# A change to a kernel

A Trainium2 kernel in raw Bass. Each change is traced through the code before it is run; then its result is given, and at the end why.

## The inputs

From the reference program:

~~~python
D_MODEL = 2048
BATCH = 1
SEQ = 256
DEPTH = 1
MEM_LEN = 256
GRID_W = 64
N_MIXERS = 4
GROUP_W = D_MODEL // N_MIXERS
ML_HEADS = 4
ML_DH = GROUP_W // ML_HEADS
ML_CHUNK = 64
ML_CONV = 3
HG_HEADS = 4
HG_DK = GROUP_W // HG_HEADS
HG_CHUNK = 16
FN_GROUPS = 4
FN_CH = GROUP_W // FN_GROUPS
NA_HEADS = 8
NA_DH = GROUP_W // NA_HEADS
NA_KH = 8
NA_KW = 16
XA_HEADS = 4
XA_DH = D_MODEL // XA_HEADS
MOE_GROUPS = 4
MOE_PER_GROUP = 8
MOE_EXPERTS = MOE_GROUPS * MOE_PER_GROUP
MOE_TOPK = 2
MOE_FF = D_MODEL // 4
MOE_BLOCK = 128
EPS = 1e-6
F32 = jnp.float32
IN_SIZES = (GROUP_W, GROUP_W, GROUP_W, GROUP_W, 4 * ML_HEADS,
            GROUP_W, GROUP_W, GROUP_W, GROUP_W, GROUP_W,
            GROUP_W,
            GROUP_W, GROUP_W, GROUP_W)
IN_W = 13 * GROUP_W + 4 * ML_HEADS
kernel_name = 'hybrid_parallel_heads_hmoe_encoder'
_drawn_inputs = setup_inputs
def setup_inputs(seed: int = 0) -> dict:
    key = jax.random.key(seed)
    ks = jax.random.split(key, 24)
    nrm = lambda k, shape, scale: jax.random.normal(k, shape, F32) * scale
    gain = lambda k, shape: 1.0 + 0.02 * jax.random.normal(k, shape, F32)
    gate_base = jnp.tile(jnp.concatenate([jnp.zeros((ML_HEADS,), F32), jnp.linspace(3.0, 6.0, ML_HEADS, dtype=F32)]), 2)
    dsc = D_MODEL ** -0.5
    return {
        'x': nrm(ks[0], (BATCH, SEQ, D_MODEL), 1.0),
        'mem': nrm(ks[1], (BATCH, MEM_LEN, D_MODEL), 1.0),
        'norm_mix': gain(ks[2], (DEPTH, D_MODEL)),
        'norm_cross': gain(ks[3], (DEPTH, D_MODEL)),
        'norm_ffn': gain(ks[4], (DEPTH, D_MODEL)),
        'norm_final': gain(ks[5], (D_MODEL,)),
        'norm_mem': gain(ks[6], (D_MODEL,)),
        'w_in': nrm(ks[7], (DEPTH, D_MODEL, IN_W), dsc),
        'mlstm_conv': nrm(ks[8], (DEPTH, ML_CONV, 2 * GROUP_W), ML_CONV ** -0.5),
        'mlstm_gate_bias': gate_base[None, :] + nrm(ks[9], (DEPTH, 4 * ML_HEADS), 0.1),
        'hgrn_lower_bound': nrm(ks[10], (DEPTH, GROUP_W), 0.1),
        'na_rpb': nrm(ks[11], (DEPTH, NA_HEADS, 2 * NA_KH - 1, 2 * NA_KW - 1), 0.05),
        'group_gain': gain(ks[12], (DEPTH, D_MODEL)),
        'w_out': nrm(ks[13], (DEPTH, D_MODEL, D_MODEL), dsc),
        'xa_wq': nrm(ks[14], (DEPTH, D_MODEL, D_MODEL), dsc),
        'xa_wk': nrm(ks[15], (DEPTH, D_MODEL, D_MODEL), dsc),
        'xa_wv': nrm(ks[16], (DEPTH, D_MODEL, D_MODEL), dsc),
        'xa_wo': nrm(ks[17], (DEPTH, D_MODEL, D_MODEL), dsc),
        'moe_router_group': nrm(ks[18], (DEPTH, D_MODEL, MOE_GROUPS), dsc),
        'moe_router_expert': nrm(ks[19], (DEPTH, D_MODEL, MOE_EXPERTS), dsc),
        'moe_w1': nrm(ks[20], (DEPTH, MOE_EXPERTS, D_MODEL, MOE_FF), dsc),
        'moe_w3': nrm(ks[21], (DEPTH, MOE_EXPERTS, D_MODEL, MOE_FF), dsc),
        'moe_w2': nrm(ks[22], (DEPTH, MOE_EXPERTS, MOE_FF, D_MODEL), MOE_FF ** -0.5),
    }
def setup_inputs(seed=0):
    import zlib
    import numpy as np
    out = dict(_drawn_inputs(seed))
    spreads = {}
    factors = {'norm_cross': 8.0, 'norm_final': 7.543, 'norm_mem': 8.0, 'na_rpb': 2.695, 'norm_ffn': 8.0}
    for name, (base, spread) in spreads.items():
        noise = np.random.default_rng([zlib.crc32(name.encode()), seed]).standard_normal(out[name].shape)
        drawn = base * np.exp(spread * noise) if base else spread * noise
        out[name] = jnp.asarray(drawn.astype(out[name].dtype))
    for name, factor in factors.items():
        out[name] = (out[name] * factor).astype(out[name].dtype)
    return out
~~~

## The kernel

This version passes the check below. Parts that the changes do not touch are left out, as marked.

~~~python
from contextlib import ExitStack
import numpy as np
import concourse.bass as bass
from concourse import mybir
ALU = mybir.AluOpType
ACT = mybir.ActivationFunctionType
AX = mybir.AxisListType
F32 = mybir.dt.float32
I32 = mybir.dt.int32
U32 = mybir.dt.uint32
U8 = mybir.dt.uint8
F32R = mybir.dt.float32r
# ... lines 13 to 19 left out
CH = 4
# ... lines 21 to 23 left out
NE = 32
NG = 4
PG = NE // NG
ECH = 4
RING_E = 3 * ECH
EB = 64
OVK = -(-(T - EB) // EB)
OVB = 2 * T // EB
# ... lines 32 to 51 left out
HG_LEVELS = 8
# ... lines 53 to 82 left out
    before = (c[:, None] < c[None, :]) * 1.0
# ... lines 84 to 101 left out
def flat(v):
    if len(v.shape) == 3:
        return v.rearrange("p a b -> p (a b)")
    return v.rearrange("p a b c -> p (a b c)")
# ... lines 106 to 109 left out
def program(nc, ins, out, dbg=None):
    dbg = dbg or {}
    with ExitStack() as ctx:
# ... lines 113 to 122 left out
        table = sb("table", [1, 128], I32)
        diag = sb("diag", [P, NT, P])
        stack = sb("stack", [P, EB])
# ... lines 126 to 128 left out
        ps = ctx.enter_context(nc.psum_tensor("ps", [P, 8, 512], F32))
# ... lines 130 to 190 left out
        xsT = arena(16, KT, SLOTS + EB)
# ... lines 192 to 197 left out
        onesm = arena(99.5, P)
        xe = [arena(88, KT, EB), arena(92, KT, EB)]
        wrow = arena(96, SLOTS + EB)
        sg, sgw = arena(98.5, ECH, EB), arena(200, ECH, EB)
        hT = arena(201, ECH, EB)
# ... lines 203 to 207 left out
        before, ones, iota, iotap = (routec[:, 0:P], routec[:, P:2 * P], routec[:, 2 * P:2 * P + SLOTS],
                                     routec[:, 2 * P + SLOTS:])
# ... lines 210 to 218 left out
        hit01, hit, slots = small(NT, 2 * NE), small(NT, NE), small(NT, NE)
# ... lines 220 to 222 left out
        n_first, n_over, st_first, st_over, st_gap, blocks, blk_in, rtmp = [small(NE) for _ in range(8)]
# ... lines 224 to 226 left out
        pm, ov_rhs = small(1), small(3, OVB)
        b_at, b_end, b_ok = small(NE + OVB), small(NE + OVB), small(NE + OVB)
# ... lines 229 to 241 left out
        S = {}
        for n in ["x_half0", "x_half1", "x_in", "mem_in", "eye_in", "rows_in", "cmix_in", "cdft_in", "cmask_in", "wg_in", "gbias_in",
# ... lines 244 to 253 left out
                  "r_pe", "r_dve", "r_act", "g_pe", "g_act", "g_dve", "row_pe", "row_act", "tab_dve",
                  "stack_dve", "xe_dve", "up_used0", "up_used1", "dn_used", "ev_g", "ev_u", "sum_g", "sum_u", "e_sg", "e_h",
                  "e_w",
                  "ev_hi", "ev_lo", "pick_one", "pick_all", "c_pe", "c_add", "h_done", "fin_dve"]:
# ... lines 258 to 280 left out
        def _(sp):
# ... lines 282 to 338 left out
            sp.wait_ge(S["g_pe"], 10)
            sp.dma_start(fgain, ins["norm_final"].rearrange("(a d) -> a d", a=1).to_broadcast([P, D])).then_inc(S["fgain_in"], 16)
            with sp.Fori(6, NE) as e:
                load_expert(e, e)
            sp.wait_ge(S["tab_dve"], 2)
            nov = sp.value_load(table[0:1, 96:97], min_val=0, max_val=OVB)
            with sp.Fori(0, OVB) as b:
                with sp.If(b < nov):
                    e = sp.value_load(table[0:1, bass.ds(b + 32, 1)], min_val=0, max_val=NE - 1)
                    load_expert(e, b + NE)
# ... lines 349 to 353 left out
        def _(pool):
            nc.gpsimd.memset(gone, 1.0).then_inc(S["pool_step"], 1)
            nc.gpsimd.memset(buf["mv"][:, :, :, P:P + 1], 1.0).then_inc(S["pool_step"], 1)
            for s in range(2 * HG_LEVELS):
                w, half = s // HG_LEVELS, 1 << (s % HG_LEVELS)
                u = 0 if w == 0 else 1
                cut = lambda x: flat(x).rearrange("p (b u t) -> p b u t", u=2, t=half)[:, :, u, :]
# ... lines 361 to 383 left out
        def _(pe):
            mm = nc.tensor.matmul
            def turn(n, src, scales, part=range(KT // 2)):
                for kk in part:
# ... lines 388 to 390 left out
                    for u in range(2):
                        for j in range(NT):
                            k = 2 * kk + u
                            if scales is None:
# ... lines 395 to 398 left out
            def turn_split(n, src, scales, part=range(KT // 2)):
                for kk in part:
# ... lines 401 to 405 left out
                    for u in range(2):
                        for j in range(NT):
                            k = 2 * kk + u
                            if scales is None:
# ... lines 410 to 420 left out
            def dense_split(g, feature_major, act, part=range(NCH)):
                b0 = 2 * (g % 2)
                a_hi, a_lo = act
                for i in part:
# ... lines 425 to 428 left out
                    for c in range(CH):
                        k, half = i * CH + c, 2 * n_split + c // 2
                        if c % 2 == 0:
                            pe.wait_ge(S["w_lo"], half + 1)
                        hi, lo = hi_ring[half % 4][:, c % 2, :], w_lo[i][:, c, :]
# ... lines 434 to 655 left out
                if hd >= 2:
                    pe.wait_ge(S["xs_oa"], hd - 1)
                    pe.wait_ge(S["xs_od"], hd - 1)
                for c in range(NH):
                    for s in range(NT):
                        last = mm(bank(2 * (hd % 2) + c // 2, 2, T)[:, c % 2, :], v[:, s, (4 * hd + c) * P:(4 * hd + c + 1) * P],
                                  xpt[hd][:, s, :], start=(s == 0), stop=(s == NT - 1))
                last.then_inc(S["xs_o"], 1)
            for n in range(1, 4):
                dense_split(G_WQ + n, True, split[G_WQ])
                if n >= 2:
                    xa_turn(n - 2)
                xa_scores(n - 1)
            xa_scores(3)
            xa_values(0)
            xa_turn(2)
            xa_values(1)
            xa_turn(3)
            xa_values(2)
            xa_values(3)
            pe.wait_ge(S["xs_oa"], XA_H)
            pe.wait_ge(S["xs_od"], XA_H)
            def logits(n):
                pe.wait_ge(S["tp_act"], n + 1)
                pe.wait_ge(S["tp_dve"], n + 1)
                if n == 0:
                    pe.wait_ge(S["wr_in"], 32)
                for k in range(4 * n, 4 * n + 4):
                    for j in range(NT):
                        last = mm(bank(6, NT, 36)[:, j, :], xT[:, k, j * P:(j + 1) * P], wr[:, k, :], start=(k == 0 and j == 0),
                                  stop=(k == KT - 1), skip_group_check=True)
                if n == 3:
                    last.then_inc(S["r_pe"], 1)
            for n in range(4):
                dense_split(G_XO + n, False, split[G_XO], part=[0])
                if n >= 1:
                    group_turned(G_XO, n - 1, turn, 0)
                dense_split(G_XO + n, False, split[G_XO], part=[1])
                if n >= 1:
                    logits(n - 1)
                dense_split(G_XO + n, False, split[G_XO], part=[2, 3])
            group_turned(G_XO, 3, turn, 0)
            logits(3)
            pe.wait_ge(S["route_in"], 16)
            pe.wait_ge(S["r_dve"], 1)
            o_ = bank(7, 3, NE)
            mm(o_[:, 0, :], before, hit[:, 0, :], start=True, stop=True)
            mm(o_[:, 1, :], before, hit[:, 1, :], start=True, stop=False)
            mm(o_[:, 1, :], ones, hit[:, 0, :], start=False, stop=True)
            mm(o_[:, 2, :], ones, hit[:, 0, :], start=True, stop=False)
            mm(o_[:, 2, :], ones, hit[:, 1, :], start=False, stop=True).then_inc(S["r_pe"], 1)
            def gather(t, b, at):
                for c in range(4):
                    for j in range(NT):
                        last = mm(ps[:, at, c * P:(c + 1) * P], hx[:, j, (4 * b + c) * P:(4 * b + c + 1) * P], sel[:, j, t * P:(t + 1) * P],
                                  start=(j == 0), stop=(j == NT - 1))
                return last
            pe.wait_ge(S["hx_act"], NT)
            pe.wait_ge(S["sel_dve"], 1)
            for b in range(4):
                gather(0, b, 4 + b).then_inc(S["g_pe"], 1)
# ... lines 717 to 723 stand in the diff
                last.then_inc(S["g_pe"], 1)
            def slot_rows():
                pe.wait_ge(S["g_act"], 4)
                for k in range(2):
                    for j in range(NT):
                        mm(ps[:, 5, (2 * k + j) * P:(2 * k + j + 1) * P], slot01[:, j, k:k + 1].to_broadcast([P, P]), ident[:], start=True, stop=True)
                pe.wait_ge(S["selg_dve"], 1)
                for j in range(NT):
# ... lines 732 to 738 stand in the diff
                elif i == 0:
                    if m == 0:
                        pe.wait_ge(S["xe_dve"], n)
                    if not (isinstance(n, int) and n == 0):
                        pe.wait_ge(S["ev_g" if m == 0 else "ev_u"], n)
                pe.wait_ge(s_up[m][i // 2], (n + 1) * 16)
                for c in range(ECH):
                    rows_ = slice(EB * (c % 2), EB * (c % 2 + 1))
                    last = mm(ps[rows_, m, :], xe[par][:, ECH * i + c, :], ring_up[m][i][:, c, :],
                              start=(i == 0 and c < 2), stop=(i == ECH - 1 and c >= 2))
                last.then_inc(S["up_used0" if m == 0 else "up_used1"], 1)
            def sums(n):
                if not (isinstance(n, int) and n == 0):
                    pe.wait_ge(S["e_h"], n)
                for m in range(2):
                    pe.wait_ge(S["ev_g" if m == 0 else "ev_u"], n + 1)
                    for c in range(ECH):
                        last = mm(bank(2 + m, ECH, EB)[:, c, :], up_ev[:, m, c * P:(c + 1) * P], stack[:], start=True, stop=True)
                    last.then_inc(S["sum_g" if m == 0 else "sum_u"], 1)
            def down(n, i):
                if i == 0:
                    pe.wait_ge(S["e_h"], n + 1)
                    if not (isinstance(n, int) and n == 0):
                        pe.wait_ge(S["ev_hi"], n * 2)
                        pe.wait_ge(S["ev_lo"], n * 2)
                    else:
                        pe.wait_ge(S["row_act"], 2)
                pe.wait_ge(s_dn[i // 2], (n + 1) * 16)
                for b in range(4):
                    last = mm(ps[EB * (b % 2):EB * (b % 2 + 1), 4 + b // 2, :], hT[:, i, :], ring_dn[i][:, b * 512:(b + 1) * 512],
                              start=(i == 0), stop=(i == ECH - 1))
                last.then_inc(S["dn_used"], 1)
            def comb(n, q, par, b0=6, behind=0):
                u, j = q // 2, q % 2
                if q == 0:
                    pe.wait_ge(S["pick_all"], n + 1)
                if j == 0:
                    pe.wait_ge(S["ev_hi"], n * 2 + (u + 1))
                    pe.wait_ge(S["ev_lo"], n * 2 + (u + 1))
                if not (isinstance(n, int) and 4 * n + q <= behind):
                    pe.wait_ge(S["c_add"], n * 4 + (q - behind))
                for part in (d_hi, d_lo):
                    for b in range(2):
                        rows_ = slice(EB * b, EB * (b + 1))
# ... lines 783 to 806 stand in the diff
                sums(n)
                for i in range(ECH):
                    down(n, i)
                for q in range(4):
# ... lines 811 to 829 stand in the diff
                    pe.wait_ge(S["c_add"], b * 4 + 4 * NE)
                    block_n(b + NE, None, 0)
                    finish_n(b + NE, 0)
        @block.scalar
        def _(act):
            fn = nc.scalar.activation
            steps, calls = [0], [0]
            def step(ins_):
                steps[0] += 1
                ins_.then_inc(S["act_step"], 1)
                act.wait_ge(S["act_step"], steps[0])
            def sqrt_table():
                fn(st[:, 60:61], ident[:, 0:1], ACT.Sqrt)
            def squares(src, to=None, halves=()):
                sqrt_table()
                to = flat(ps[:, 0:4, :]) if to is None else to
                for name in halves[:1]:
                    act.wait_ge(S[name], 16)
                step(fn(to, src[:, 0, :], ACT.Square, accum_out=st[:, 0:1]))
                for name in halves[1:]:
                    act.wait_ge(S[name], 16)
                fn(to, src[:, 1, :], ACT.Square, accum_out=st[:, 1:2]).then_inc(S["sq_act"], 1)
            def rsqrt(w):
                calls[0] += 1
                act.wait_ge(S["var_dve"], calls[0])
                fn(st[:, 16:16 + w], st[:, 8:8 + w], ACT.Sqrt).then_inc(S["rs_act"], 1)
            def turned(n, dst, gain, part=range(KT // 2)):
                for kk in part[::2]:
                    act.wait_ge(S["tp_pe"], n * (KT // 2) + kk + 1)
                    for u in range(2):
                        k = 2 * kk + u
                        last = fn(dst[:, k, :], ps[:, 4 + kk % 2, u * T:(u + 1) * T], ACT.Copy, scale=cols[:, gain * KT + k:gain * KT + k + 1])
                    last.then_inc(S["tp_act"], 1)
            def turned_hi(n, dst, gain, part=range(KT // 2)):
                for kk in part:
                    act.wait_ge(S["ts_pe"], n * (KT // 2) + kk + 1)
                    for u in range(2):
                        k = 2 * kk + u
                        last = fn(dst[:, k, :], ps[:, 4 + kk % 4, u * T:(u + 1) * T], ACT.Copy, scale=cols[:, gain * KT + k:gain * KT + k + 1])
                    last.then_inc(S["ts_hi"], 1)
            def high(g, part):
                for i in part:
                    act.wait_ge(s_ring[i], 16 * (g + 1))
                    if g * NCH + i >= 2:
                        act.wait_ge(S["chunk_used"], g * NCH + i - 1)
                    n, hi_ring = split_chunk(g, i)
                    for u in range(2):
                        fn(hi_ring[(2 * n + u) % 4][:], ring_a[i][:, 2 * u:2 * u + 2, :], ACT.Copy).then_inc(S["w_hi"], 1)
            def dense_out(g, dst, scale=1.0):
                act.wait_ge(S["chunk_used"], NCH * (g + 1))
                fn(dst, ps[:, 2 * (g % 2), :] if len(dst.shape) == 2 else bank(2 * (g % 2), NH, P), ACT.Copy, scale=scale).then_inc(S["proj_a"], 1)
            def w_in_out(g, name, fm, _, scale):
                if name == "mv":
                    dst = buf[name][:, 0, :, 0:P]
                elif fm:
                    dst = flat(buf[name][:, 0:2, :])
                else:
                    dst = buf[name][:, 0, :]
                dense_out(g, dst, scale)
                if g == 0:
                    act.wait_ge(S["wg_in"], 16)
                    fn(wg_hi[:], wg, ACT.Copy).then_inc(S["wg_hi"], 1)
                if g == 2:
                    act.wait_ge(S["conv_dve"], 1)
                    fn(flat(buf["q"]), flat(buf["q"]), ACT.Silu).then_inc(S["silu_act"], 1)
                    act.wait_ge(S["conv_dve"], 2)
                    fn(flat(buf["k"]), flat(buf["k"]), ACT.Silu).then_inc(S["silu_act"], 1)
                if g in (3, 4, 8):
# ... lines 898 to 900 left out
                    fn(flat(b_), flat(b_), ACT.Sigmoid if g == 3 else ACT.Silu).then_inc(S["silu_act"], 1)
# ... lines 902 to 909 left out
            squares(x0, flat(ps[:, 4:8, :]), ("x_half0", "x_half1"))
# ... lines 911 to 936 left out
            for g in range(G_IN + 1):
# ... lines 938 to 941 left out
                if g == 1:
                    act.wait_ge(S["mem_in"], 16)
                    act.wait_ge(S["ts_lo"], KT // 2)
                    squares(mem, flat(ps[:, 4:8, :]))
# ... lines 946 to 954 left out
                if g == G_IN - 1:
                    act.wait_ge(S["fn_pe"], 1)
                    fn(fa[:, 0].rearrange("p g c n -> p (g c n)"), flat(ps[:, 4:6, :]), ACT.Copy).then_inc(S["fn_act"], 1)
# ... lines 958 to 963 left out
            gates_f = [flat(buf[name]) for name in ("hff", "hfb")]
            for w in range(2):
                fn(flat(htmp[w]), gates_f[w], ACT.Abs).then_inc(S["hp_act"], 1)
            for w in range(2):
                act.wait_ge(S["hp_act"], w + 1)
                fn(flat(htmp[w]), flat(htmp[w]), ACT.Exp, scale=-1.0).then_inc(S["hp_act"], 1)
            high(G_WK, (1,))
            for w in range(2):
                act.wait_ge(S["hp_act"], w + 3)
                fn(flat(htmp[w]), flat(htmp[w]), ACT.Ln, bias=1.0).then_inc(S["hp_act"], 1)
# ... lines 974 to 976 left out
            for w in range(2):
                act.wait_ge(S["hp_dve"], w + 1)
                fn(gates_f[w], flat(htmp[w]), ACT.Exp).then_inc(S["hp_act"], 1)
# ... lines 980 to 985 left out
            for s in range(2 * HG_LEVELS):
                act.wait_ge(S["h_sub"], s + 1)
                fn(flat(he[s % 2]), flat(he[s % 2]), ACT.Exp).then_inc(S["h_exp"], 1)
                high_of(s + HG_LEAD + 1)
                if (s + HG_LEAD) % NCH == 3:
                    g = G_WK + (s + HG_LEAD) // NCH
                    dense_out(g, flat(kT[:, 4 * (g - G_WK):4 * (g - G_WK) + 2, :]))
# ... lines 993 to 1034 left out
            high(G_WQ, (2, 3))
            squares(h, arena(184, D))
            rsqrt(NT)
            def xa_exp(hd):
                act.wait_ge(S["xs_max"], hd + 1)
                if hd >= 1:
                    act.wait_ge(S["xs_diag"], hd)
                for j in range(NT):
                    fn(xp[hd][:, j, :], bank(4 + hd, NT, T)[:, j, :], ACT.Exp, bias=st[:, 52 + j:53 + j], scale=st[:, 62 + j:63 + j],
                       accum_out=st[:, 54 + j:55 + j]).then_inc(S["xs_p"], 1)
            def xa_turned(hd):
                act.wait_ge(S["xs_t"], hd + 1)
                fn(flat(xpt[hd]), ps[:, 4 + hd, :], ACT.Copy).then_inc(S["xs_tev"], 1)
            def xa_out_hi(hd):
                b0 = 2 * (hd % 2)
                act.wait_ge(S["xs_o"], hd + 1)
                fn(split[G_XO][0][:, 4 * hd:4 * hd + 4, :].rearrange("p c t -> p (c t)"), flat(ps[:, b0:b0 + 2, :]), ACT.Copy).then_inc(S["xs_oa"], 1)
            for n in range(5):
                g = G_WQ + n
                if 1 <= n < 4:
                    high(g, (0, 1))
                if n >= 1:
                    dense_out(g - 1, flat(qT[:, 4 * n - 4:4 * n - 2, :]))
                if n >= 2:
                    xa_exp(n - 2)
                if n >= 3:
                    xa_turned(n - 3)
                if 1 <= n < 4:
                    high(g, (2, 3))
            xa_exp(3)
            xa_out_hi(0)
            xa_turned(2)
            xa_out_hi(1)
            xa_turned(3)
            xa_out_hi(2)
            xa_out_hi(3)
            def part_square(n, j):
                fn(arena(88, 512), h[:, j, GW * n:GW * (n + 1)], ACT.Square, accum_out=st[:, 44 + 4 * j + n:45 + 4 * j + n]).then_inc(S["sq_part"], 1)
            for n in range(5):
                if n < 4:
                    high(G_XO + n, (0, 1))
                if n >= 1:
                    act.wait_ge(S["proj_a"], G_XO + n)
                    act.wait_ge(S["proj_b"], G_XO + n)
                    if n >= 2:
                        act.wait_ge(S["sq_part"], 2 * n - 2)
                    part_square(n - 1, 0)
                    turned(0, xT, 2, part=range(2 * n - 2, 2 * n))
                    act.wait_ge(S["sq_part"], 2 * n - 1)
                    part_square(n - 1, 1)
                if n < 4:
                    high(G_XO + n, (2, 3))
            sqrt_table()
            rsqrt(NT)
            act.wait_ge(S["rms_dve"], 1)
            for j in range(NT):
                fn(hx[:, j, :].rearrange("p (k q) -> p k q", k=KT), h[:, j, :].rearrange("p (q k) -> p k q", k=KT), ACT.Copy,
                   scale=st[:, 40 + j:41 + j]).then_inc(S["hx_act"], 1)
            act.wait_ge(S["r_dve"], 2)
            for j in range(NT):
                step(fn(gexp, logit[:, j, 0:NG], ACT.Exp, bias=negm[:, j:j + 1], scale=st[:, 40 + j:41 + j], accum_out=gsum[:, j:j + 1]))
            act.wait_ge(S["r_dve"], 3)
# ... lines 1097 to 1103 stand in the diff
                last.then_inc(S["g_act"], 1)
            def up_out(n, m):
                act.wait_ge(S["up_used0" if m == 0 else "up_used1"], n * ECH + ECH)
                if not (isinstance(n, int) and n == 0):
                    act.wait_ge(S["sum_g" if m == 0 else "sum_u"], n)
                fn(up_ev[:, m, :].rearrange("p (c q) -> p c q", c=ECH), ps[:, m, :].rearrange("p (q c) -> p c q", c=ECH), ACT.Copy).then_inc(S["ev_g" if m == 0 else "ev_u"], 1)
            def silu(n):
                act.wait_ge(S["sum_g"], n + 1)
                if not (isinstance(n, int) and n == 0):
                    act.wait_ge(S["e_h"], n)
                fn(flat(sg), flat(bank(2, ECH, EB)), ACT.Silu).then_inc(S["e_sg"], 1)
            def down_hi(n, load):
                for i in range(0, ECH, 2):
                    act.wait_ge(S["dn_used"], n * ECH + i + 2)
                    if load is not None:
                        act.dma_start(pair_dn[i // 2], down_chunk(load, i)).then_inc(s_dn[i // 2], 16)
                for u in range(2):
                    if not (isinstance(n, int) and n == 0):
                        act.wait_ge(S["c_pe"], n * 4 - 2 + 2 * u)
                    fn(d_hi[u][:], ps[:, 4 + u, :], ACT.Copy).then_inc(S["ev_hi"], 1)
            def block_n(n, back):
                if back is not None:
                    silu(back)
                if back is not None:
                    down_hi(back, n)
                up_out(n, 0)
                up_out(n, 1)
            def finish_n(n):
                silu(n)
                down_hi(n, None)
            block_n(0, None)
            act.wait_ge(S["row_pe"], 1)
            fn(flat(rows_s), ps[:, 5, :], ACT.Copy).then_inc(S["row_act"], 1)
            act.wait_ge(S["r_dve"], 4)
            fn(wrow[:, 0:SLOTS], ps[:, 4, :], ACT.Copy).then_inc(S["row_act"], 1)
            block_n(1, 0)
            with act.Fori(2, NE) as e:
                block_n(e, e - 1)
            finish_n(NE - 1)
            act.wait_ge(S["tab_dve"], 2)
            nov = act.value_load(table[0:1, 96:97], min_val=0, max_val=OVB)
            with act.Fori(0, OVB) as b:
                with act.If(b < nov):
                    e = act.value_load(table[0:1, bass.ds(b + 32, 1)], min_val=0, max_val=NE - 1)
                    act.wait_ge(S["dn_used"], b * ECH + NE * ECH)
                    for i in range(0, ECH, 2):
                        act.dma_start(pair_dn[i // 2], down_chunk(e, i)).then_inc(s_dn[i // 2], 16)
                    block_n(b + NE, None)
                    finish_n(b + NE)
            for j in range(NT):
                act.wait_ge(S["h_done"], 1)
                fn(arena(104, D), h[:, j, :], ACT.Square, accum_out=st[:, 0:1]).then_inc(S["sq_act"], 1)
                rsqrt(1)
        @block.vector
        def _(dve):
            V = nc.vector
            steps, calls, norms = [0], [0], [0]
            def step(ins_):
                steps[0] += 1
                ins_.then_inc(S["dve_step"], 1)
                dve.wait_ge(S["dve_step"], steps[0])
            def rsqrt(w, inv):
# ... lines 1166 to 1224 left out
            def w_in_out(g, name, fm, _, scale):
                if name == "mv":
                    dst = buf[name][:, 1, :, 0:P]
                elif fm:
                    dst = flat(buf[name][:, 2:4, :])
# ... lines 1230 to 1277 left out
            V.tensor_tensor(stack[:], ident[:, 0:EB], ident[:, EB:2 * EB], ALU.add).then_inc(S["stack_dve"], 1)
# ... lines 1279 to 1286 left out
            def ml_weights(hd):
# ... lines 1288 to 1294 left out
                for w in range(2):
# ... lines 1296 to 1300 left out
                    for a, z, at in cuts:
                        last = V.scalar_tensor_tensor(flat(msw[w][:, a:z, :]), sc[:, at * P:(at + z - a) * P], P ** -0.5,
                                                      flat(mw[w][:, a:z, :]), ALU.mult, ALU.mult)
# ... lines 1304 to 1315 left out
            for g in range(G_IN + 1):
# ... lines 1317 to 1334 left out
                if g == G_IN - 1:
# ... lines 1336 to 1339 left out
                    V.tensor_copy(fa[:, 1].rearrange("p g c n -> p (g c n)"), flat(ps[:, 6:8, :])).then_inc(S["fn_dve"], 1)
# ... lines 1341 to 1353 left out
            for w, name in enumerate(("hff", "hfb")):
                f = flat(buf[name])
                dve.wait_ge(S["hp_act"], w + 5)
                step(V.scalar_tensor_tensor(flat(he[w]), f, 0.0, flat(htmp[w]), ALU.min, ALU.subtract))
                V.tensor_tensor(flat(htmp[w]), flat(he[w]), f, ALU.subtract).then_inc(S["hp_dve"], 1)
# ... lines 1359 to 1368 left out
            V.tensor_tensor(flat(hqk[1]), flat(buf["hff"]), flat(buf["hfb"]), ALU.add).then_inc(S["hp_dve"], 1)
            def halves(x, half):
                vv = flat(x).rearrange("p (b u t) -> p b u t", u=2, t=half)
                return vv[:, :, 0, :], vv[:, :, 1, :]
            def decay(s):
                w, half = s // HG_LEVELS, 1 << (s % HG_LEVELS)
# ... lines 1375 to 1377 left out
                (e0_, e1_), (b0_, b1_) = halves(he[s % 2], half), halves(hb[w], half)
                mid = (b0_[:, :, half - 1:half] if w == 0 else b1_[:, :, 0:1]).to_broadcast(list(b0_.shape))
# ... lines 1380 to 1385 left out
            def queries(s):
                w, half = s // HG_LEVELS, 1 << (s % HG_LEVELS)
# ... lines 1388 to 1391 left out
                V.tensor_tensor(halves(hqk[s % 2], half)[u], halves(he[s % 2], half)[u], halves(buf["hq"], half)[u],
# ... lines 1393 to 1420 left out
            for s in range(2 * HG_LEVELS):
# ... lines 1422 to 1427 left out
                if s >= 1 and (s - 1 + HG_LEAD) % NCH == 3:
                    g = G_WK + (s - 1 + HG_LEAD) // NCH
                    dense_out(g, flat(kT[:, 4 * (g - G_WK) + 2:4 * (g - G_WK) + 4, :]))
# ... lines 1431 to 1512 left out
            def xa_out_lo(hd):
# ... lines 1514 to 1516 left out
                V.tensor_tensor(heads(split[G_XO][1]), flat(ps[:, b0:b0 + 2, :]), heads(split[G_XO][0]).bitcast(F32),
                                ALU.subtract).then_inc(S["xs_od"], 1)
            for n in range(5):
# ... lines 1520 to 1522 left out
                if n >= 1:
                    dense_out(g - 1, flat(qT[:, 4 * n - 2:4 * n, :]))
# ... lines 1525 to 1543 left out
            V.memset(onesm, 1.0)
# ... lines 1545 to 1549 left out
            dve.wait_ge(S["r_pe"], 1)
# ... lines 1551 to 1573 left out
            step(V.tensor_tensor(hit01, iota[:, 0:NE].unsqueeze(1).unsqueeze(1).to_broadcast([P, NT, 2, NE]),
                                 e01.unsqueeze(3).to_broadcast([P, NT, 2, NE]), ALU.is_equal))
            V.tensor_tensor(hit, hit01[:, :, 0, :], hit01[:, :, 1, :], ALU.add).then_inc(S["r_dve"], 1)
            dve.wait_ge(S["r_pe"], 2)
            rank = bank(7, 3, NE)
            count = rank[:, 2, :]
            one32 = ones[:, 0:NE]
            step(V.tensor_scalar(n_first, count, float(EB), None, ALU.min))
            V.tensor_tensor(n_over, count, n_first, ALU.subtract)
            step(V.tensor_tensor_scan(st_first, one32, n_first, 0.0, ALU.mult, ALU.add))
            step(V.tensor_tensor_scan(st_over, one32, n_over, st_first[:, NE - 1:NE], ALU.mult, ALU.add))
            V.tensor_tensor(st_first, st_first, n_first, ALU.subtract)
            step(V.tensor_tensor(st_over, st_over, n_over, ALU.subtract))
            step(V.scalar_tensor_tensor(st_gap, st_over, float(-EB), st_first, ALU.add, ALU.subtract))
            step(V.scalar_tensor_tensor(slots, rank[:, 0:NT, :], float(EB), bc_mid(st_gap, NT), ALU.is_ge, ALU.mult))
            step(V.tensor_tensor(slots, slots, rank[:, 0:NT, :], ALU.add))
            step(V.tensor_tensor(slots, slots, bc_mid(st_first, NT), ALU.add))
            step(V.tensor_tensor(hit01, hit01, slots.unsqueeze(2).to_broadcast([P, NT, 2, NE]), ALU.mult))
# ... lines 1592 to 1599 left out
            def first_tokens(b):
                dve.wait_ge(S["g_pe"], b + 1)
                V.tensor_tensor(xe[0][:, 4 * b:4 * b + 4, :], bank(4 + b, 4, P)[:, :, 0:EB], bc_last(ffn_gain[:, 4 * b:4 * b + 4], EB),
                                ALU.mult).then_inc(S["g_dve"], 1)
            def gathered(t, half):
                dve.wait_ge(S["g_pe"], 2 * t + half + 3)
                for b in range(2):
                    k = 8 * half + 4 * b
                    last = V.tensor_tensor(xsT[:, k:k + 4, t * P:(t + 1) * P], bank(6 + b, 4, P), bc_last(ffn_gain[:, k:k + 4], P), ALU.mult)
                last.then_inc(S["g_dve"], 1)
# ... lines 1610 to 1626 left out
            step(V.tensor_tensor(w1, vdif, w0, ALU.mult))
            first_tokens(2)
            step(weighted(0))
            first_tokens(3)
            weighted(1).then_inc(S["selg_dve"], 1)
            step(V.tensor_scalar(pm, iotap, float(EB), float(-EB), ALU.is_ge, ALU.mult))
            step(V.tensor_tensor(pm, pm, iotap, ALU.add))
            step(V.tensor_scalar(blocks, n_over, 0.0, None, ALU.is_gt))
            for k in range(1, OVK):
                step(V.tensor_scalar(rtmp, n_over, float(k * EB), None, ALU.is_gt))
                step(V.tensor_tensor(blocks, blocks, rtmp, ALU.add))
            step(V.tensor_tensor_scan(blk_in, one32, blocks, 0.0, ALU.mult, ALU.add))
            step(V.tensor_scalar(rtmp, blk_in, iotap, None, ALU.is_le))
            step(V.tensor_reduce(eid, rtmp, AX.X, ALU.add))
            step(V.tensor_scalar(eid, eid, float(NE - 1), None, ALU.min))
            step(V.tensor_tensor(blocks, blk_in, blocks, ALU.subtract))
            step(V.scalar_tensor_tensor(blocks, blocks, float(-EB), st_over, ALU.mult, ALU.add))
            step(V.tensor_scalar(rtmp, iota[:, 0:NE], eid, None, ALU.is_equal))
            step(V.tensor_tensor(rtmp, rtmp, blocks, ALU.mult))
            step(V.tensor_reduce(ost, rtmp, AX.X, ALU.add))
            step(V.scalar_tensor_tensor(ost, iotap, float(EB), ost, ALU.mult, ALU.add))
            step(V.tensor_scalar(ost, ost, float(SLOTS), None, ALU.min))
            step(V.tensor_tensor(st_over, st_over, n_over, ALU.add))
            step(V.tensor_scalar(rtmp, iota[:, 0:NE], eid, None, ALU.is_equal))
            step(V.tensor_tensor(rtmp, rtmp, st_over, ALU.mult))
            step(V.tensor_reduce(oend, rtmp, AX.X, ALU.add))
            for k, col_ in enumerate((eid, ost, oend)):
                last = V.tensor_scalar(ov_rhs[:, k, :], ident[:, 0:OVB], col_, None, ALU.mult)
            last.then_inc(S["r_dve"], 1)
            V.tensor_copy(table[0:1, 0:NE], st_first[0:1, :]).then_inc(S["tab_dve"], 1)
            def start_of(n):
                at = n if isinstance(n, int) else bass.ds(n, 1)
                return dve.value_load(table[0:1, at:at + 1] if isinstance(n, int) else table[0:1, at], min_val=0, max_val=SLOTS)
            def tokens(n, s, par):
                if not (isinstance(n, int) and n <= 1):
                    dve.wait_ge(S["up_used1"], n * ECH - ECH)
                V.tensor_copy(xe[par], xsT[:, :, bass.ds(s, EB)]).then_inc(S["xe_dve"], 1)
            def gating(n, s):
                dve.wait_ge(S["e_sg"], n + 1)
                V.tensor_tensor(sgw, sg, bc_mid(wrow[:, bass.ds(s, EB)], ECH), ALU.mult).then_inc(S["e_w"], 1)
                dve.wait_ge(S["e_w"], n + 1)
                dve.wait_ge(S["sum_u"], n + 1)
                if not (isinstance(n, int) and n == 0):
                    dve.wait_ge(S["dn_used"], n * ECH)
                V.tensor_tensor(flat(hT), flat(bank(3, ECH, EB)), flat(sgw), ALU.mult).then_inc(S["e_h"], 1)
            def picked(n, par):
                at = slice(n, n + 1) if isinstance(n, int) else bass.ds(n, 1)
                if isinstance(n, int) and n == 0:
                    dve.wait_ge(S["xs_t"], XA_H)
                V.tensor_scalar(ptmp, rows_s[:, 0, :], b_at[:, at], None, ALU.is_equal).then_inc(S["pick_one"], 1)
                dve.wait_ge(S["pick_one"], n + 1)
                if not (isinstance(n, int) and n <= 1):
                    dve.wait_ge(S["c_pe"], n * 4 - 4)
                V.scalar_tensor_tensor(pick[par][:], rows_s[:, 1, :], b_at[:, at], ptmp, ALU.is_equal, ALU.add).then_inc(S["pick_all"], 1)
            def down_lo(n):
                for u in range(2):
                    dve.wait_ge(S["ev_hi"], n * 2 + (u + 1))
                    if not (isinstance(n, int) and n == 0):
                        dve.wait_ge(S["c_pe"], n * 4 - 2 + 2 * u)
                    V.tensor_tensor(d_lo[u][:], ps[:, 4 + u, :], d_hi[u][:].bitcast(F32), ALU.subtract).then_inc(S["ev_lo"], 1)
            def add(n, q, b0=6):
                u, j = q // 2, q % 2
# ... lines 1689 to 1702 stand in the diff
                gating(n, s)
                picked(n, par)
                down_lo(n)
                for q in range(4):
                    add(n, q, 6 - 6 * (q % 2))
            dve.wait_ge(S["tab_dve"], 1)
            dve.wait_ge(S["g_act"], 4)
# ... lines 1710 to 1737 stand in the diff
                block_n(e * 2 + 5, start_of(e * 2 + 5), 1, True)
                block_n(e * 2 + 6, start_of(e * 2 + 6), 0, True)
            block_n(NE - 3, start_of(NE - 3), 1, True)
            block_n(NE - 2, start_of(NE - 2), 0, False)
            finish_n(NE - 1, start_of(NE - 1), 1)
            nov = dve.value_load(table[0:1, 96:97], min_val=0, max_val=OVB)
            with dve.Fori(0, OVB) as b:
                with dve.If(b < nov):
                    n = b + NE
                    s = start_of(b + 64)
                    dve.wait_ge(S["up_used1"], n * ECH)
                    tokens(n, s, 0)
                    finish_n(n, s, 0)
            V.tensor_copy(st[:, 61:62], ident[:, 0:1]).then_inc(S["h_done"], 1)
            for j in range(NT):
                norms[0] += 1
                dve.wait_ge(S["sq_act"], norms[0])
                rsqrt(1, 1.0 / D)
                dve.wait_ge(S["fgain_in"], 16)
                V.scalar_tensor_tensor(h[:, j, :], h[:, j, :], st[:, 24:25], fgain, ALU.mult, ALU.mult).then_inc(S["fin_dve"], 1)
INS = ["x", "mem", "norm_mix", "norm_cross", "norm_ffn", "norm_final", "norm_mem", "w_in", "mlstm_conv", "mlstm_gate_bias",
       "na_rpb", "group_gain", "w_out", "xa_wq", "xa_wk", "xa_wv", "xa_wo", "moe_router_group", "moe_router_expert",
       "moe_w1", "moe_w3", "moe_w2"]
def kernel(**inputs):
    import numpy as _np
    import concourse.bacc as _bacc
    from concourse import mybir as _mybir
    from concourse.bass_utils import run_bass_kernel_spmd as _run
    nc = _bacc.Bacc("TRN2", target_bir_lowering=False, num_devices=1)
    arrays, aps = {}, {}
    given = {n: inputs[n] for n in INS}
    given.update(constants())
    for name, a in given.items():
        a = _np.ascontiguousarray(a)
        arrays[f"in_{name}_dram"] = a
        aps[name] = nc.dram_tensor(f"in_{name}_dram", a.shape, _mybir.dt.from_np(a.dtype), kind="ExternalInput").ap()
    out = nc.dram_tensor("out_0_dram", (1, T, D), _mybir.dt.float32, kind="ExternalOutput").ap()
    program(nc, aps, out)
    r = _run(nc, [arrays], core_ids=[0])
    return r.results[0]["out_0_dram"]
~~~

## The check

Each version is built for the chip and then run in the instruction-level simulator with its race detector on. The run must end, and the outputs must be finite and agree with the reference within bounds. A version can fail by a data race, a semaphore race, a deadlock, NaN or inf, wrong values, a read of memory that it has not written, or a refusal by the build. The simulator fills memory that was never written with NaN and refuses most reads of bytes that still belong to an earlier tile. The race detector takes semaphore waits and drains, with what follows from them, as order. Queue order serves between TensorE's matmuls and transposes, except in the row-tile case below; on another engine it does not order a compute instruction's write after an earlier compute instruction's read, whatever the distance. It also counts as data races, when nothing orders them, two engines on one PSUM bank and 32-partition quadrant, reads included; two matmuls from different row tiles of one tiling mode into one bank and quadrant; and two Pool instructions in which different Q7 cores both read or both write the same 16 partitions, the cores being counted from each operand's start partition. A wait on an engine's compute instruction covers its earlier compute instructions. Most reads of SBUF or PSUM bytes last written under another tensor's name are refused, padding included.

## Change 1, to the kernel above

~~~diff
--- before.py
+++ after.py
@@ -717,7 +717,6 @@
             def gather_half(t, half):
                 if t == 1 and half == 0:
                     pe.wait_ge(S["sel_dve"], 2)
-                    pe.wait_ge(S["g_act"], 4)
                 pe.wait_ge(S["g_dve"], 2 * t + half + 2)
                 for b in range(2):
                     last = gather(t, 2 * half + b, 6 + b)
@@ -732,7 +731,7 @@
                     last = mm(ps[:, 4, :], onesm, sel_g[:, j, :], start=(j == 0), stop=(j == NT - 1))
                 last.then_inc(S["row_pe"], 1)
                 pe.wait_ge(S["r_dve"], 4)
-                mm(ps[:, 2, 0:3 * OVB], onesm, flat(ov_rhs), start=True, stop=True).then_inc(S["r_pe"], 1)
+                mm(ps[:, 2, 4 * EB:4 * EB + 3 * OVB], onesm, flat(ov_rhs), start=True, stop=True).then_inc(S["r_pe"], 1)
             def up(n, m, i, par):
                 if isinstance(n, int) and n == 0:
                     pe.wait_ge(S["g_dve"], i + 1)
@@ -783,24 +782,26 @@
                         last = mm(ps[:, b0 + b, :], pick[par][rows_, j * P:(j + 1) * P], part[u][rows_, :],
                                   start=(part is d_hi), stop=(part is d_lo))
                 last.then_inc(S["c_pe"], 1)
-            def block_n(n, back, par, half=None):
+            def block_n(n, back, par, halves=()):
                 up(n, 0, 0, par)
                 if back is not None:
                     sums(back)
                 up(n, 0, 1, par)
+                if halves:
+                    if back >= 1:
+                        pe.wait_ge(S["c_add"], 4 * back)
+                    gather_half(*halves[0])
                 if back is not None:
                     for i in range(ECH):
                         down(back, i)
-                if half is not None:
-                    if back >= 1:
-                        pe.wait_ge(S["c_add"], 4 * back)
+                for half in halves[1:]:
                     gather_half(*half)
                 up(n, 0, 2, par)
                 up(n, 0, 3, par)
                 for i in range(ECH):
                     up(n, 1, i, par)
-                    if half is not None and i == 0:
-                        pe.wait_ge(S["g_dve"], 2 * half[0] + half[1] + 3)
+                    if halves and i == 0:
+                        pe.wait_ge(S["g_dve"], 2 * halves[-1][0] + halves[-1][1] + 3)
                     if back is not None:
                         comb(back, i, 1 - par)
             def finish_n(n, par):
@@ -811,19 +812,16 @@
                     comb(n, q, par, 6 - 6 * (q % 2), 1)
             block_n(0, None, 0)
             slot_rows()
-            gather_half(1, 0)
-            gather_half(1, 1)
-            pe.wait_ge(S["tab_dve"], 2)
-            pe.wait_ge(S["g_dve"], 6)
-            block_n(1, 0, 1, (2, 0))
-            block_n(2, 1, 0, (2, 1))
-            block_n(3, 2, 1, (3, 0))
-            block_n(4, 3, 0, (3, 1))
+            block_n(1, 0, 1, ((1, 0), (1, 1)))
+            block_n(2, 1, 0, ((2, 0), (2, 1)))
+            block_n(3, 2, 1, ((3, 0),))
+            block_n(4, 3, 0, ((3, 1),))
             block_n(5, 4, 1)
             with pe.Fori(0, NE // 2 - 3) as e:
                 block_n(e * 2 + 6, e * 2 + 5, 0)
                 block_n(e * 2 + 7, e * 2 + 6, 1)
             finish_n(NE - 1, 1)
+            pe.wait_ge(S["tab_dve"], 2)
             nov = pe.value_load(table[0:1, 96:97], min_val=0, max_val=OVB)
             with pe.Fori(0, OVB) as b:
                 with pe.If(b < nov):
@@ -1097,7 +1095,7 @@
             fn(vdif, vdif, ACT.Exp).then_inc(S["r_act"], 1)
             act.wait_ge(S["ffn_in"], 16)
             for b in range(4):
-                act.wait_ge(S["g_dve"], b + 1)
+                act.wait_ge(S["g_pe"], b + 1)
                 for c in range(4):
                     k = 4 * b + c
                     last = fn(xsT[:, k, 0:P], ps[:, 4 + b, c * P:(c + 1) * P], ACT.Copy, scale=ffn_gain[:, k:k + 1])
@@ -1689,14 +1687,19 @@
                 hv = h[:, j, 1024 * u:1024 * (u + 1)]
                 dve.wait_ge(S["c_pe"], n * 4 + (q + 1))
                 V.tensor_tensor(hv, flat(ps[:, b0:b0 + 2, :]), hv, ALU.add).then_inc(S["c_add"], 1)
-            def block_n(back, s_back, par, then, half=None):
+            def block_n(back, s_back, par, then, halves=()):
                 gating(back, s_back)
-                if then:
+                for half in halves[:1]:
+                    gathered(*half)
+                if then and (1, 1) not in halves:
                     tokens(back + 2, start_of(back + 2), par)
                 picked(back, par)
                 down_lo(back)
-                if half is not None:
+                for half in halves[1:]:
                     gathered(*half)
+                if (1, 1) in halves:
+                    dve.wait_ge(S["g_dve"], 6)
+                    tokens(back + 2, start_of(back + 2), par)
                 for q in range(4):
                     add(back, q)
             def finish_n(n, s, par):
@@ -1710,28 +1713,26 @@
             tokens(1, start_of(1), 1)
             V.memset(wrow[:, SLOTS:], 0.0)
             V.memset(xsT[:, :, SLOTS:], 0.0)
-            gathered(1, 0)
-            gathered(1, 1)
             dve.wait_ge(S["r_pe"], 3)
-            V.tensor_copy(table[0:1, 32:32 + OVB], ps[0:1, 2, 0:OVB])
-            V.tensor_copy(table[0:1, 64:64 + OVB], ps[0:1, 2, OVB:2 * OVB])
+            ov = ps[:, 2, 4 * EB:4 * EB + 3 * OVB]
+            V.tensor_copy(table[0:1, 32:32 + OVB], ov[0:1, 0:OVB])
+            V.tensor_copy(table[0:1, 64:64 + OVB], ov[0:1, OVB:2 * OVB])
             V.tensor_copy(table[0:1, 96:97], blk_in[0:1, NE - 1:NE])
             V.tensor_copy(b_at[:, 0:NE], st_first)
-            V.tensor_copy(b_at[:, NE:], ps[:, 2, OVB:2 * OVB])
+            V.tensor_copy(b_at[:, NE:], ov[:, OVB:2 * OVB])
             V.tensor_tensor(b_end[:, 0:NE], st_first, n_first, ALU.add)
-            step(V.tensor_copy(b_end[:, NE:], ps[:, 2, 2 * OVB:3 * OVB]))
+            step(V.tensor_copy(b_end[:, NE:], ov[:, 2 * OVB:3 * OVB]))
             step(V.tensor_scalar(b_at, b_at, pm, 1.0, ALU.add, ALU.add))
             step(V.tensor_tensor(b_ok, b_at, b_end, ALU.is_le))
             step(V.tensor_tensor(b_at, b_at, b_ok, ALU.mult))
             V.tensor_scalar(b_at, b_at, -1.0, None, ALU.add).then_inc(S["tab_dve"], 1)
             dve.wait_ge(S["tab_dve"], 2)
-            dve.wait_ge(S["g_dve"], 6)
             dve.wait_ge(S["row_act"], 2)
-            block_n(0, 0, 0, True, (2, 0))
-            block_n(1, start_of(1), 1, True, (2, 1))
+            block_n(0, 0, 0, True, ((1, 0), (1, 1)))
+            block_n(1, start_of(1), 1, True, ((2, 0), (2, 1)))
             dve.wait_ge(S["g_dve"], 8)
-            block_n(2, start_of(2), 0, True, (3, 0))
-            block_n(3, start_of(3), 1, True, (3, 1))
+            block_n(2, start_of(2), 0, True, ((3, 0),))
+            block_n(3, start_of(3), 1, True, ((3, 1),))
             dve.wait_ge(S["g_dve"], 10)
             block_n(4, start_of(4), 0, True)
             with dve.Fori(0, NE // 2 - 4) as e:
~~~

### Trace

1. The diff, hunk by hunk.
 - PE `gather_half`: drops `pe.wait_ge(S["g_act"], 4)`; banks 6 and 7.
 - PE `slot_rows`: the overflow matmul moves from columns 0:24 to 256:280 of PSUM bank 2 (EB = 64, OVB = 2*256/64 = 8).
 - PE `block_n`: takes a tuple of halves. The first is gathered after `up(n, 0, 1)`, the rest after `down`; the `g_dve` wait uses the last half.
 - PE top level: `gather_half(1, 0)` and `(1, 1)` move into block 1, both halves of tile 2 into block 2. The waits on `tab_dve` 2 and `g_dve` 6 leave that place; `tab_dve` 2 returns before `pe.value_load`.
 - ACT evacuation of banks 4 to 7: waits on `g_pe` b+1 in place of `g_dve` b+1.
 - DVE `block_n`: first half after `gating`, the others after `down_lo`; tokens late when (1, 1) is among the halves.
 - DVE top level: the two early `gathered` calls go, reads of bank 2 use view `ov`, the `g_dve` 6 wait goes, block calls get new halves.

2. The removed `g_act` wait. `slot_rows()` runs before `block_n(1, ...)` on PE and begins with `pe.wait_ge(S["g_act"], 4)`. PE has therefore already waited for ACT's four evacuations before any `gather_half` writes banks 6 and 7. DVE's reads of those banks are covered by `g_dve` >= 4 for half (1, 0), from `2*1+0+2`. This one closes on `slot_rows`' own first line.

3. The new columns of bank 2. A bank holds 512 fp32, and 256:280 fits. `bank(2 + m, ECH, EB)` covers 4*64 = 256 columns, so `sums` for m = 0 writes 0:256 and the bytes are disjoint from the overflow rows. `start=True` clears bits over the bank and not data, as the Trainium skill's PSUM page states, so the values would survive. Bytes are not the only thing, though: the engines still meet on one bank.

4. Can PE's `sums(0)` write bank 2 while DVE still reads `ov`? In the old order PE waited `tab_dve` 2 before `block_n(1, 0, 1, ...)`, and `tab_dve` reaches 2 only with the last DVE instruction after the `ov` copies. That wait now stands before `nov = pe.value_load(...)`, after `finish_n(NE - 1, 1)`.
 PE's path from the overflow matmul (`r_pe` 3) to `sums(0)` is now: `up(1, 0, 0, 1)`, then `sums(0)`. The waits met are:
 - in `up`, for n = 1, i = 0, m = 0: `xe_dve` >= 1, `ev_g` >= 1, and `s_up[0][0]` >= 32;
 - in `sums(0)`: no `e_h` wait as n is 0; `ev_g` >= 1 and, for m = 1, `ev_u` >= 1.
 `xe_dve` 1 comes from DVE's `tokens(1, start_of(1), 1)`, which DVE issues before `dve.wait_ge(S["r_pe"], 3)` and the `ov` reads. `ev_g` and `ev_u` come from ACT's `up_out(0, m)`, which waits on `up_used0`/`up_used1` alone. The ring semaphores come from DMA; the code that issues the up-projection loads is left out, but for chunk 1 a reload would follow use of the ring by block 0, not the DVE table.
 None of these follows DVE's `V.tensor_copy(table[0:1, 32:32 + OVB], ov[0:1, 0:OVB])` or the `b_at`, `b_end` copies. PE's write to bank 2, all partitions, is unordered with DVE's reads of bank 2. The PSUM page says collisions go by bank and quadrant, not by address, and the check counts them.

5. Does ACT's `silu(0)` also meet those reads? It waits `sum_g` >= 1 and reads bank 2. It follows `sums(0)`, not the DVE copies, so on the printed waits it is likewise unordered with the `ov` reads. ACT's evacuations of rows before it wait on `row_pe` and `r_dve` 4, and `r_dve` 4 precedes the copies on DVE.

6. ACT's new wait. DVE's `first_tokens(b)` does `dve.wait_ge(S["g_pe"], b + 1)`, then reads `bank(4 + b, 4, P)[:, :, 0:EB]` and increments `g_dve`. ACT now does `act.wait_ge(S["g_pe"], b + 1)` and reads `ps[:, 4 + b, c * P:(c + 1) * P]`. With b = 0, both are released by the same `g_pe` 1 and read bank 4 on all partitions; with b = 3, both read bank 7 at `g_pe` 4.
 Is there another path that orders them? ACT's earlier waits are `r_dve` 3 and `ffn_in`. For b = 2 and 3 the printed DVE order places `first_tokens(2)` after `step(V.tensor_tensor(w1, vdif, w0, ...))`, and `vdif` is ACT's exponential, produced before ACT's loop; that orders the exponential before DVE, not DVE's read before ACT's read. In the other direction, DVE waits `g_act` 4 only after `tab_dve` 1, past all four calls. The calls for b = 0 and 1 are in lines left out, but b = 2 and 3 are printed and have no edge either way. ACT and VectorE reads of one bank and quadrant count, and the PSUM page reports that such a read pair raises `PSUM_COLLISION`. This is a second unordered pair, met earlier.

7. Bank 4 and bank 5 reuse after the weaker `g_act`. `g_act` 4 no longer implies DVE has finished `first_tokens`. `block_n(0, None, 0)` ran `up(0, 0, i)` with `g_dve` >= i+1 up to 4, so DVE's reads of banks 4 to 7 are ordered before `slot_rows` writes bank 5 and bank 4. No further fault here.

8. Deadlock in block 1. PE: `sums(0)`, gather (1, 0) at `g_dve` 4, making `g_pe` 5, then `down(0)` at `e_h` 1. DVE: `gating(0)` gives `e_h` 1, then `gathered(1, 0)` waits `g_pe` 5 and gives `g_dve` 5. `down_lo(0)` waits `ev_hi`, which ACT gives after `dn_used` 4. PE's gather (1, 1) waits `g_dve` 5, gives `g_pe` 6; `gathered(1, 1)` gives `g_dve` 6, then `comb(0)` passes its `g_dve` wait 2+1+3 = 6. Nothing circular.

9. Block 2 and token ranges. PE waits `c_add` 4 before half (2, 0), with `g_dve` 6; then 7 for (2, 1), 8 before comb. `tokens(2)` starts at most at slot 128 and reads to 192, after `g_dve` 6. `tokens(3)` reads at most to 256, still inside tile 1. `tokens(4)`, up to 320, follows the `g_dve` 8 wait. Blocks 3 and 4 (4*2 = 8 and 12 of `c_add`) use (3, 0) and (3, 1) as before, and the loop from block 6 on has no halves.

10. Weighing. Step 6 is met first: ACT and DVE read banks 6 and 7 on the same `g_pe` counts with no edge between them. Step 4 adds PE writing bank 2 against DVE's `ov` reads after the `tab_dve` wait moved away. Both are order faults that hold whatever the timing. Values would probably be right in a simulation, and no hang was found. The forecast is a data race on a PSUM bank.

Verdict before the run: it fails with a data race (chance of passing: 4 in 100).

### Result

The version failed with a data race.

~~~text
PsumBankConflict: PSUM bank conflict (core 0): Activation READ(ps) and the earlier DVE READ(ps) both use PSUM bank 4, partitions 0-31, and nothing orders them: the earlier instruction is DVE instruction #750 and engine Activation is only synchronized with DVE instructions through #749.
Prior Instruction I-10319 : DVE TensorTensor wait:S[g_pe]>=1 out=[dt.float32@arena_set+22528:[[51712, 128], [1, 256]]] in=[dt.float32@ps_set+2048:[[4096, 128], [128, 4], [1, 64]], dt.float32@ffn_gain_set:[[16, 128], [1, 4], [0, 64]]] op=AluOpType.mult  update:S[g_dve]++1
Current Instruction I-8686 : ACT Activation wait:S[g_pe]>=1 out=[dt.float32@arena_set+4096:[[51712, 128], [1, 128]]] in=[dt.float32@ps_set+2048:[[4096, 128], [1, 128]], 0, dt.float32@ffn_gain_set:[[16, 128], [1, 1]], 0] func=ActivationFunctionType.Copy 
~~~

## Trying a fix

Step 6 found it: the ACT read released by `g_pe` 1 meets the DVE read, #750, in bank 4, partitions 0-31, while ACT is synchronized only through #749. ACT needs `g_dve` again. Steps 4 and 5 need `tab_dve` 2 before block 1.

~~~diff
--- before.py
+++ after.py
@@ -813,4 +813,5 @@
             block_n(0, None, 0)
             slot_rows()
+            pe.wait_ge(S["tab_dve"], 2)
             block_n(1, 0, 1, ((1, 0), (1, 1)))
             block_n(2, 1, 0, ((2, 0), (2, 1)))
@@ -822,5 +823,4 @@
                 block_n(e * 2 + 7, e * 2 + 6, 1)
             finish_n(NE - 1, 1)
-            pe.wait_ge(S["tab_dve"], 2)
             nov = pe.value_load(table[0:1, 96:97], min_val=0, max_val=OVB)
             with pe.Fori(0, OVB) as b:
@@ -1096,5 +1096,5 @@
             act.wait_ge(S["ffn_in"], 16)
             for b in range(4):
-                act.wait_ge(S["g_pe"], b + 1)
+                act.wait_ge(S["g_dve"], b + 1)
                 for c in range(4):
                     k = 4 * b + c
~~~

`g_dve` b+1 puts each ACT read after `first_tokens(b)`. `tab_dve` 2 puts `sums(0)`, and through `sum_g` also `silu(0)`, after the `ov` reads. DVE reaches that count needing `r_pe` 3 and `g_act` 4, both supplied before block 1, so no cycle arises. The gathers stay inside the blocks. The remaining risk is a left-out line whose memory reuse relied on the earlier gathers of tile 1. Chance of passing: 86 in 100.

The patched version passed the check.

The run confirms that the two waits together pass the check; the patched version was not run on a chip. The patch cures the reported fault. The `tab_dve` hunks were not tested alone, so the need for them rests on the trace. Placed before block 1, that wait also holds back `up(1, 0, 0, 1)`, which does not touch bank 2. It gives up that overlap and ACT's earlier start at `g_pe`; the gathers stay inside the blocks.

## Why change 1 failed

The deciding rule is the check's and the Trainium skill's PSUM page's: two engines may not be on one bank and 32-partition quadrant unordered, reads included. Before the change, `act.wait_ge(S["g_dve"], b + 1)` protected these lines, because `first_tokens` increments `g_dve` when its read completes. On a chip the PSUM page measured a ScalarE read with a VectorE read raising `PSUM_COLLISION`, mostly with wrong data for the readers.

The trace in hindsight. Step 6 decided it: it set the two `g_pe` waits side by side and found no other edge. It proved the pair from printed lines for b = 2 and 3 only, because the calls for b = 0 and 1 are left out. The message reports b = 0 and settles the doubt for that call; the call for b = 1 is neither printed nor reported.

The second fault, in steps 4 and 5, holds on the printed lines: `sums(0)` could write bank 2 while DVE reads `ov`, and `silu(0)` could read it. The failing run stopped before showing it, and no run had `g_dve` restored without the `tab_dve` wait. The patched version has both. Step 4's remark on ring reloads rested partly on left-out lines.

To carry over. When a consumer's wait is moved from another reader's semaphore to the producer's, check whether that other reader uses the same PSUM bank and quadrant from another engine, because read against read needs an order too.
